# A change to a kernel

A Trainium2 kernel in raw Bass. Each change is traced through the code before it is run; then its result is given, and at the end why.

## The inputs

From the reference program:

~~~python
D_MODEL = 1024
BATCH = 1
SEQ = 512
DEPTH = 1
D_INNER = 2 * D_MODEL
SSD_HEAD_DIM = 64
SSD_HEADS = D_INNER // SSD_HEAD_DIM
SSD_GROUPS = 4
SSD_HEADS_PER_GROUP = SSD_HEADS // SSD_GROUPS
SSD_STATE = 128
CONV_WIDTH = 4
CHUNK = 128
XBC_WIDTH = D_INNER + 2 * SSD_GROUPS * SSD_STATE
DT_MIN = 0.001
DT_MAX = 0.1
POOL_WINDOWS = (2, 4, 8, 16)
POOL_GROUPS = len(POOL_WINDOWS)
POOL_WIDTH = D_MODEL
POOL_GROUP_WIDTH = POOL_WIDTH // POOL_GROUPS
N_BRANCHES = 2
D_FF = 4 * D_MODEL
N_MOD = 6
NORM_EPS = 1e-5
IN_SPLITS = (D_INNER,
             D_INNER + XBC_WIDTH,
             D_INNER + XBC_WIDTH + SSD_HEADS,
             D_INNER + XBC_WIDTH + SSD_HEADS + POOL_WIDTH)
IN_COLS = IN_SPLITS[-1] + N_BRANCHES * D_MODEL
DEPTH_2 = 2
CHUNK_2 = 64
N_META = 16
Q_BLOCK = 128
N_A = max(1, DEPTH_2 // 2)
N_B = DEPTH_2 - N_A
N_HEADS = 8
A_HEAD_DIM = D_MODEL // N_HEADS
A_KV_HEADS = 2
IDX_HEADS = 8
IDX_DIM = 64
TOPK_MAX = 256
A_Q = N_HEADS * A_HEAD_DIM
D_FF_2 = 2816
def setup_inputs(seed=0):
    out = dict(first_inputs(seed))
    for name, value in second_inputs(seed + 1).items():
        if name != "x":
            out[name + "_2"] = value
    return out
def setup_inputs(seed=0):
    import zlib
    import numpy as np
    out = dict(_drawn_inputs(seed))
    spreads = {}
    factors = {'conv_b': 6.65,
     'qn_a_2': 8.0,
     'kn_a_2': 8.0,
     'kn_b_2': 7.225,
     'qn_b_2': 8.0,
     'lam_q1_2': 64.0,
     'lam_k1_2': 64.0,
     'lam_q2_2': 8.0,
     'lam_k2_2': 5.276,
     'conv_b_2': 5.967,
     'subln_b_2': 2.734}
    for name, (base, spread) in spreads.items():
        noise = np.random.default_rng([zlib.crc32(name.encode()), seed]).standard_normal(out[name].shape)
        drawn = base * np.exp(spread * noise) if base else spread * noise
        out[name] = __import__('jax').numpy.asarray(drawn.astype(out[name].dtype))
    for name, factor in factors.items():
        out[name] = (out[name] * factor).astype(out[name].dtype)
    return out
~~~

## The kernel

This version passes the check below. Parts that the changes do not touch are left out, as marked.

~~~python
import math
from contextlib import ExitStack
import numpy as np
import concourse.bass as bass
from concourse import mybir
ALU = mybir.AluOpType
ACT = mybir.ActivationFunctionType
AX_X = mybir.AxisListType.X
F32 = mybir.dt.float32
F32R = mybir.dt.float32r
BF16 = mybir.dt.bfloat16
P = 128
D = 1024
KD = D // P
S = 512
META = 16
T = META + S
TH = T // 2
NT = S // P
BIG = 1e30
REMOVED = -3e38
TOP = 128
D_INNER = 2048
HEADS, HDIM, GROUPS, STATE = 32, 64, 4, 128
HPG = HEADS // GROUPS
GW = HPG * HDIM
XBC = D_INNER + 2 * GROUPS * STATE
NX, NZ = XBC // P, D_INNER // P
# ... lines 29 to 33 left out
PAD = 16
UPW = PAD + S
QH = 8
FF2 = 2816
NF = FF2 // P
# ... lines 39 to 51 left out
TILE = T * 4
TILE1 = S * 4
A_R = 0
A_HH = A_R + KD * TILE
A_HL = A_HH + KD * TILE
A_RING = A_HL + KD * TILE
A_CONST = A_RING + 6 * 4096
A_MISC = A_CONST + 6464
# ... lines 60 to 71 stand in the diff
    nf = np.maximum(n, 1).astype(np.float32)
    large = me + (np.log(nf / np.float32(me)) / np.float32(math.log(128 / me)) * np.float32(nb - me)).astype(np.int32)
    large = np.minimum(large, nb - 1)
    bucket = np.where(rel > 0, nb, 0) + np.where(n < me, n, large)
    oh = (bucket[None, :] == np.arange(32)[:, None]).astype(np.float32)
# ... lines 77 to 82 left out
        self.eng, self.sem, self.n, self.turn = eng, sem, 0, 0
# ... lines 84 to 89 left out
class Linear:
    def __init__(self, plan, groups, src, hi, lo, kts=(8,), cols=P, block1=True, kbase=None):
        self.U0, self.G0 = plan["U"], plan["G"]
        self.groups, self.src, self.hi, self.lo, self.kts, self.cols = groups, src, hi, lo, kts, cols
        self.upg = len(kts)
        self.block1 = block1
        self.kbase = kbase
        self.last = False
        plan["U"] += groups * self.upg
        plan["G"] += groups
def pair_loop(eng, link, lo, hi, body, per=0):
# ... lines 101 to 118 left out
def two_block_program(nc, I, out):
    ctx = ExitStack()
    with ctx:
        sems = {}
        def sem(name):
            if name not in sems:
                sems[name] = ctx.enter_context(nc.semaphore(name))
            return sems[name]
        def at(name, shape, dt, addr):
            return nc.alloc_sbuf_tensor_at(name, shape, dt, offset=BASE + addr)
        PS = ctx.enter_context(nc.psum_tensor("PS", [P, 8, 512], F32))
        def bank(b):
            return PS[:, b, :]
        R = at("resid", [P, KD, T], F32, A_R)
        HH = at("op_hi", [P, KD, T], F32R, A_HH)
        HL = at("op_lo", [P, KD, T], F32R, A_HL)
# ... lines 135 to 144 stand in the diff
        inv_count = at("inv_count", [P, 4, PAD], F32, A_CONST + 3072 + PG * 512 + 256)
        small = at("small", [P, 64], F32, A_CONST + 3072 + PG * 512 + 512)
        assert 3072 + PG * 512 + 768 <= 6464
        rs = at("rstd", [P, T], F32, A_MISC)
        sacc = at("sumsq", [P, T], F32, A_MISC + TILE)
# ... lines 150 to 154 left out
        F = A_F
# ... lines 156 to 160 left out
        A_Z = F + 49664
        zT = at("z", [P, NZ, S], F32, A_Z)
        A_S = A_Z + 32768
        xn = at("x_norm", [P, NT, D], F32, A_HH)
        xnT = at("x_normT", [P, KD, T], F32, A_HL)
        wada = [at(f"w_ada{i}", [P, 8, 512], F32, a)
                for i, a in enumerate((A_Z, A_Z + 16384, A_S + 8320, F + 24576))]
        ADA_FIRST = (2, 3, 0, 1)
        ada_acc = [at(f"ada_acc{i}", [P, 512], F32, A_MISC + (3 + i) * TILE if i < 4 else
                      A_S + 8320 + (i - 4) * 2048 if i < 9 else
# ... lines 171 to 178 stand in the diff
        yo = at("y_tok", [P, GW], F32, A_S + 14336)
        stt_ = at("state", [P, GW], F32, A_S + 16384)
        btok = at("b_tok", [P, P], F32, A_S + 18432)
        dtT = at("dtT", [HEADS, 4, S], F32, A_S + 19200)
        dtok = at("dt_tok", [P, 6, NT, HEADS], F32, A_S + 27392)
# ... lines 184 to 189 stand in the diff
        PHh = at("pool_hi", [P, KD, S], F32R, A_S)
        PHl = at("pool_lo", [P, KD, S], F32R, F)
        FH = at("ff_hi", [P, 16, S], F32R, F)
        FL = at("ff_lo", [P, 16, S], F32R, F + 32768)
        MB = at("bias", [P, QH, T], F32, F)
# ... lines 195 to 239 left out
        GH = at("ff2_hi", [P, NF, T], F32R, F)
        GL = at("ff2_lo", [P, NF, T], F32R, F + NF * TILE)
        uu = [at(f"ff2_u{i}", [P, 2 + T], F32, F + 2 * NF * TILE + i * 2144) for i in range(2)]
        cc = [at(f"ff2_c{i}", [P, T], F32, F + 2 * NF * TILE + 4288 + i * TILE) for i in range(2)]
# ... lines 244 to 249 stand in the diff
            v = w.rearrange("(k p) n -> p k n", p=P)
            def src(g, t, par, j, kt, cols):
                return v[:, 8 * j:8 * j + kt, bass.ds(g * P + col0, cols)]
            return src
        w_in, w_bs, w_bp, w_out = I["w_in"][0], I["w_branch_ssd"][0], I["w_branch_pool"][0], I["w_out"][0]
# ... lines 255 to 257 left out
        def down_src(w, k0):
            v = w.rearrange("(k p) n -> p k n", p=P)
            def src(g, t, par, j, kt, cols):
                return v[:, k0 + 8 * j:k0 + 8 * j + kt, bass.ds(g * P, cols)]
            return src
        def up2_src(w):
            v = w.rearrange("(k p) n -> p k n", p=P)
            def src(g, t, par, j, kt, cols):
                return v[:, :, bass.ds(t * P + par * FF2, cols)]
            return src
        TILES_A = ("i0", "i1", "i2", "i3", "kw", "k0", "q0", "q1", "q2", "q3", "v0", "k1", "q4", "q5", "v1", "q6", "q7")
        def ia_src(g):
            kind, n = TILES_A[g][0], TILES_A[g][1:]
# ... lines 271 to 282 left out
        L = {}
# ... lines 284 to 296 left out
        for half in range(2):
            L[f"oa{half + 1}"] = Linear(plan, KD, down_src(I["w_o_a_2"][0], 4 * half), *((HH, HL), (OAh, OAl))[half],
                                        kts=(4,), block1=False)
        L["f0u"] = Linear(plan, 2 * NF, up2_src(I["w_up_2"][0]), HH, HL, block1=False)
        L["f0d"] = Linear(plan, KD, down_src(I["w_down_2"][0], 0), GH, GL, kts=(8, 8, 6), block1=False)
# ... lines 302 to 308 stand in the diff
            return c % 2, t * l.upg + c // 2
        def unit_of(l, t, par, j):
            return t * (2 * l.upg) + (l.U0 + par * l.upg + j)
        def acc_of(l, par):
            b = 2 * ((l.G0 + par) % 2)
            return PS[:, b:b + 2, :]
        def acc_view(l, par, rows=P):
            a = acc_of(l, par)
            return a[0:rows, 0, :] if l.block1 else a[0:rows, :, 0:TH]
        def halves(ap):
            return ap.rearrange("p (a n) -> p a n", a=2)
        def load(sp, l):
            def body(g, t, par):
                for j, kt in enumerate(l.kts):
                    slot, fills = slot_of(l, t, par, j)
                    sp.wait_ge(sem("w_split"), unit_of(l, t, par, j) + 1)
                    sp.dma_start(wraw[slot][:, 0:kt, 0:l.cols], l.src(g, t, par, j, kt, l.cols)).then_inc(
                        sem(f"w_landed{slot}"), 16)
# ... lines 327 to 331 left out
        def split_hi(act, l, t, par, j, ks=8):
            slot, fills = slot_of(l, t, par, j, 2)
            act.wait_ge(sem(f"w_landed{slot}"), fills * 16 + 16)
            act.wait_ge(sem("units_done"), unit_of(l, t, par, j) + 1)
            act.activation(whi[slot][:, 0:ks, :], wraw[slot][:, 0:ks, :], ACT.Copy).then_inc(sem("w_hi_ready"), 1)
        def split_lo(dve, l, t, par, j, ks=8):
            slot, _ = slot_of(l, t, par, j, 2)
            dve.wait_ge(sem("w_hi_ready"), unit_of(l, t, par, j) + 3)
            dve.tensor_tensor(wlo[slot][:, 0:ks, :], wraw[slot][:, 0:ks, :], whi[slot][:, 0:ks, :].bitcast(F32),
                              ALU.subtract).then_inc(sem("w_split"), 1)
        def evac_loop(act, l, evac, after=None, link=None, per=0, first=0, between=None,
                      start=0, stop=None):
# ... lines 344 to 346 left out
                        act.wait_ge(sem("units_done"), unit_of(l, t, par, j) + 1)
# ... lines 348 to 379 left out
                    body(n + par, n // 2, par, False)
        def evacuated(eng, l, t, par):
            eng.wait_ge(sem("evacuated"), t * 2 + (l.G0 + par + 3))
        def products_of(pe, l, t, par, ready=None):
# ... lines 384 to 390 stand in the diff
                pe.wait_ge(sem("w_split"), unit_of(l, t, par, j) + 3)
                for k in range(kt):
                    kk = 8 * j + k + (l.kbase(2 * t + par) if l.kbase else 0)
                    if ready:
                        pe.wait_ge(sem(ready[0]), ready[1] + kk + 1)
                    for w, x in ((whi, l.hi), (whi, l.lo), (wlo, l.hi)):
                        for h, (c0, cn) in enumerate(cols):
                            last = pe.matmul(a[0:l.cols, h, 0:cn], w[slot][:, k, 0:l.cols], x[:, kk, c0:c0 + cn],
                                             start=(j == 0 and k == 0 and w is whi and x is l.hi),
                                             stop=(j == l.upg - 1 and k == kt - 1 and w is wlo))
                last.then_inc(sem("units_done"), 1)
# ... lines 402 to 414 left out
        NORM = {"n1": (0, 0), "n2": (1, None), "n3": (2, 1), "n4": (3, 2), "n5": (4, 3),
# ... lines 416 to 424 left out
        def norm_root(act, name, c0, eps):
            act.wait_ge(sem("norm_sum"), NORM[name][0] + 1)
            src = bank(6) if c0 else PS[:, 6:8, 0:TH]
            dst = rs[:, META:T] if c0 else halves(rs[:, :])
# ... lines 429 to 503 left out
        def times_c(dve, link, n, k0=0, k1=KD):
            u, slot, fill = (ADA_FIRST[n], n, 1) if n < 4 else (n, n % 2, n // 2)
# ... lines 506 to 516 left out
        def resid_evac(act, name, l, gate=None):
            c0 = META if l.block1 else 0
            def evac(g, t, par):
                act.wait_ge(sem("added"), t * 2 + (ADDED[name] + par + 1))
                dst = et[par][:, c0:T] if l.block1 else halves(et[par][:, :])
                scale = 1.0 if gate is None else modc[:, bass.ds(g + gate, 1)]
                act.activation(dst, acc_view(l, par), ACT.Copy, scale=scale).then_inc(sem("evacuated"), 1)
# ... lines 524 to 529 left out
            act.wait_ge(sem("evacuated"), l.G0 + g + 3)
# ... lines 531 to 539 left out
                dve.wait_ge(sem("units_done"), unit_of(l, t, par, l.upg - 1) + 1)
                dve.tensor_tensor(r, r, acc_view(l, par), ALU.add).then_inc(sem("evacuated"), 1)
# ... lines 542 to 553 left out
        def resid_add(pool, link, name, l, stats=None):
# ... lines 555 to 659 left out
        STEPS = [(i // 4, i % 4) for i in range(16)]
# ... lines 661 to 664 left out
        def _(sp):
# ... lines 666 to 686 left out
            for name, src in (("qn_b_2", I["qn_b_2"]), ("kn_b_2", I["kn_b_2"].rearrange("(o p) -> o p", o=1))):
                r = ROWS[name]
                for half in range(2):
                    sp.dma_start(prow[r % P:r % P + 1, r // P, half * 64:half * 64 + 64], src).then_inc(
# ... lines 691 to 693 left out
            sp.dma_start(inv_count[:], I["const_inv_count"]).then_inc(sem("small_in"), 16)
            sp.dma_start(cst[:, 0:1], I["dt_bias"].rearrange("o h -> h o")).then_inc(sem("small_in"), 16)
            sp.dma_start(cst[:, 1:2], I["a_log"].rearrange("o h -> h o")).then_inc(sem("small_in"), 16)
            sp.dma_start(dskip[:], I["d_skip"].to_broadcast([P, HEADS])).then_inc(sem("small_in"), 16)
            def head_rows(j):
                sp.wait_ge(sem("hn_rec"), 4 + j + 1)
                sp.dma_start(head_scratch[4 + j], head_ms[:]).then_inc(sem("hn_rows"), 16)
                sp.wait_ge(sem("hn_rows"), 64 + 16 * (j + 1))
                for n in range(4):
                    for hd in range(2):
                        src = bass.AP(head_scratch.tensor, (4 + j) * 32 * 132 + (2 * n + hd) * 132,
                                      [[0, 64], [8 * 132, 4], [1, 132]])
                        sp.dma_start(sqB[n][64 * hd:64 * hd + 64, :].rearrange("p (q n) -> p q n", q=4), src).then_inc(
                            sem("hn_bc"), 16)
            def head_rows_A(b):
                sp.wait_ge(sem("hn_rec"), b + 1)
                sp.dma_start(head_scratch[b], head_msA[:]).then_inc(sem("hn_rows"), 16)
                sp.wait_ge(sem("hn_rows"), 16 * (b + 1))
# ... lines 712 to 718 stand in the diff
                            head_rows_A(("ia", 12, "ia", 14, "oa1", 1, "oa1", 4).index(g) // 2)
                        sp.wait_ge(sem("w_split"), l.U0 + g + 1)
                        slot = (l.U0 + g) % 2
                        src = l.src(g, 0, 0, 0, l.kts[0], P)
                        sp.dma_start(wraw[slot][:, 0:l.kts[0], 0:72 if (name, g) == ("ia", 4) else P], src).then_inc(
                            sem(f"w_landed{slot}"), 16)
# ... lines 725 to 728 left out
                for g in range(24):
                    if g >= 8 and (g - 8) % 6 == 0:
                        head_rows((g - 8) // 6)
                    sp.wait_ge(sem("w_split"), l.U0 + g + 1)
                    slot = (l.U0 + g) % 2
                    sp.dma_start(wraw[slot][:], qkv_src(g)).then_inc(sem(f"w_landed{slot}"), 16)
                head_rows(3)
            for t in range(NT):
                sp.wait_ge(sem("out_ready"), t + 1)
                sp.dma_start(out[0, t * P:(t + 1) * P, :], otok[:, t, :]).then_inc(sem("out_written"), 16)
            sp.wait_ge(sem("out_written"), 16 * NT)
        @block.gpsimd
        def _(pool):
# ... lines 742 to 744 left out
            pool.sem_inc(sem("w_split"), 2)
            for b in range(2):
                pool.memset(ub[b][:, 0:4], 0.0).then_inc(sem("conv_pad"), 1)
            for n in range(12):
                u, slot = (ADA_FIRST[n], n) if n < 4 else (n, n % 2)
                if n >= 4:
# ... lines 751 to 756 stand in the diff
                    pool.wait_ge(sem("ssd_x"), i + 1)
                    if i == 0:
                        pool.wait_ge(sem("small_in"), 64)
                    dsk = dskip[:, g * HPG:(g + 1) * HPG].unsqueeze(2).to_broadcast([P, HPG, HDIM])
                    x3 = xsb[:].rearrange("p (h d) -> p h d", h=HPG)
                    pool.tensor_tensor(x3, x3, dsk, ALU.mult).then_inc(sem("ssd_skip"), 1)
                if i == 16:
                    pool.wait_ge(sem("ssd_out"), 16)
                    pool.memset(up[:, :, 0:PAD], 0.0).then_inc(sem("pool_pad"), 1)
                j = i - 5
                if 0 <= j < 16:
# ... lines 768 to 774 stand in the diff
                    sq = acc if j % 4 == 0 else sqt
                    link(pool.tensor_tensor(zT[:, j, :], zT[:, j, :], xbc[:, j, :], ALU.mult))
                    if j % 4 == 0:
                        pool.tensor_tensor(acc[:, 0:S], zT[:, j, :], zT[:, j, :], ALU.mult).then_inc(sem("gn_sq"), 1)
                    else:
                        link(pool.tensor_tensor(sqt[:, 0:S], zT[:, j, :], zT[:, j, :], ALU.mult))
                        pool.tensor_tensor(acc[:, 0:S], acc[:, 0:S], sqt[:, 0:S], ALU.add).then_inc(sem("gn_sq"), 1)
                    pool.wait_ge(sem("gn_sq"), j + 1)
            for k in range(KD):
                w = k // 2
                pool.wait_ge(sem("evacuated"), L["u"].G0 + k + 3)
# ... lines 786 to 790 left out
                for s in range(w + 1):
                    dst = et[s % 2]
# ... lines 793 to 796 left out
                pool.tensor_tensor(up[:, k, PAD:UPW], src[:, PAD:UPW], up[:, k, PAD:UPW], ALU.subtract).then_inc(
# ... lines 798 to 872 left out
        def _(act):
# ... lines 874 to 876 left out
            act.sem_inc(sem("evacuated"), 2)
# ... lines 878 to 913 left out
            def conv_in(g, t, par):
                act.wait_ge(sem("conv_done"), t * 2 + par + 1)
                act.wait_ge(sem("conv_out"), t * 2 + par + 1)
                act.activation(ca[par][:], acc_view(L["xbc"], par), ACT.Identity, scale=pcol("conv_w", 3 * NX + g),
                               bias=pcol("conv_b", g))
                act.activation(ub[par][:, 4:4 + S], acc_view(L["xbc"], par), ACT.Copy).then_inc(sem("evacuated"), 1)
            def conv_silu(g, t, par):
                act.wait_ge(sem("conv_done"), t * 2 + par + 2)
                act.activation(tile_of(xbc, g - 1), ca[1 - par][:], ACT.Silu).then_inc(sem("conv_out"), 1)
            def dt_in(g, t, par):
                act.wait_ge(sem("small_in"), 64)
                act.activation(dtT[:, 0, :], acc_view(L["dt"], par, HEADS), ACT.Identity, bias=cst[:, 0:1]).then_inc(
                    sem("evacuated"), 1)
            evac_loop(act, L["dt"], dt_in)
            act.wait_ge(sem("evacuated"), L["dt"].G0 + 3)
            act.activation(dtT[:, 1, :], dtT[:, 0, :], ACT.Abs).then_inc(sem("dt_act"), 1)
            act.activation(cst[:, 2:3], cst[:, 1:2], ACT.Exp).then_inc(sem("dt_act"), 1)
            act.wait_ge(sem("dt_act"), 2)
            act.activation(dtT[:, 1, :], dtT[:, 1, :], ACT.Exp, scale=-1.0).then_inc(sem("dt_act"), 1)
            def dt_steps(g):
                sums = bank(5)[:, 0:256]
                if g == 1:
                    act.wait_ge(sem("dt_u"), 1)
                    act.activation(dtT[:, 3, :], dtT[:, 2, :], ACT.Ln).then_inc(sem("dt_act"), 1)
                elif g == 4:
                    act.wait_ge(sem("dt_trans"), 1)
                    act.activation(dtok[:, 0:2, :, :].rearrange("p a t h -> p (a t h)"), bank(6)[:, 0:256],
                                   ACT.Copy).then_inc(sem("dt_tok"), 1)
                elif g == 6:
                    act.wait_ge(sem("dt_sums"), 1)
                    act.activation(dtok[:, 2:4, :, :].rearrange("p a t h -> p (a t h)"), sums, ACT.Copy).then_inc(
# ... lines 945 to 950 stand in the diff
            evac_loop(act, L["xbc"], conv_in, lambda g, t, par: (g, t, par) != (0, 0, 0) and conv_silu(g, t, par),
                      first=8, between=dt_steps, stop=8)
            evac_loop(act, L["xbc"], conv_in, conv_silu, start=8)
            conv_silu(NX, NX // 2, 0)
# ... lines 955 to 984 stand in the diff
                    if gg >= 2:
                        act.wait_ge(sem("y_v"), 4 * (gg - 1))
                    act.activation((rs if gg % 2 == 0 else vt[1])[:, 0:S], bank(7), ACT.Sqrt, scale=1.0 / GW,
                                   bias=eps_col(EPS1)).then_inc(sem("gn_std"), 1)
                if i >= 17:
                    for j in (2 * i - 34, 2 * i - 33):
                        act.wait_ge(sem("y_v"), j + 1)
                        act.activation(YH[:, j, :], zT[:, j, :], ACT.Copy).then_inc(sem("y_hi"), 1)
            for j in (14, 15):
                act.wait_ge(sem("y_v"), j + 1)
                act.activation(YH[:, j, :], zT[:, j, :], ACT.Copy).then_inc(sem("y_hi"), 1)
            act.wait_ge(sem("y_ready"), 16)
            evac_loop(act, L["gates"], lambda g, t, par: act.activation(
                tile_of(zT, g), acc_view(L["gates"], par), ACT.Sigmoid).then_inc(sem("evacuated"), 1))
            def branch_evac(name):
                def evac(g, t, par):
                    act.wait_ge(sem("added"), t * 2 + (ADDED[name] + par + 1))
                    act.activation(et[par][:, 0:S], acc_view(L[name], par), ACT.Copy).then_inc(sem("evacuated"), 1)
                return evac
            act.wait_ge(sem("pooled"), KD)
            evac_loop(act, L["bs"], branch_evac("bs"), lambda g, t, par: act.activation(
                tile_of(HH[:, :, META:T], g), tile_of(up[:, :, PAD:UPW], g), ACT.Copy).then_inc(sem("pooled_hi"), 1))
            act.wait_ge(sem("added"), ADDED["bs"] + KD + 2)
            for g in range(KD):
                l = L["pw"]
                act.wait_ge(sem("units_done"), l.U0 + g + 1)
                if g >= 2:
                    act.wait_ge(sem("pw_ready"), g - 1)
                act.activation(et[g % 2][:, 0:S], acc_view(l, g % 2), ACT.Copy,
                               scale=pcol("pool_scale", g)).then_inc(sem("evacuated"), 1)
                act.wait_ge(sem("evacuated"), l.G0 + g + 3)
# ... lines 1016 to 1028 left out
                    act.activation(et[par][:, 0:S], acc_view(l, par), ACT.Relu).then_inc(sem("evacuated"), 1)
# ... lines 1030 to 1049 left out
                act.wait_ge(sem("units_done"), l.U0 + g + 1)
# ... lines 1051 to 1054 left out
                    act.activation(halves(iq[:, g, :]), src, ACT.Copy).then_inc(sem("evacuated"), 1)
                elif name == "kw":
                    act.activation(halves(kwt[0:72, :]), src, ACT.Copy).then_inc(sem("evacuated"), 1)
                elif name[0] == "v":
                    act.wait_ge(sem("ki_ready"), 1)
                    act.activation(halves(rs[:, :]), src, ACT.Copy).then_inc(sem("evacuated"), 1)
# ... lines 1061 to 1065 left out
                    act.activation(halves(sq[:, :]), src, ACT.Square).then_inc(sem("evacuated"), 1)
                split_hi(act, l, g // 2, g % 2, 0, split_ks(l, g))
            def index_relu(i):
                for h in range(QH):
# ... lines 1070 to 1073 left out
                    act.activation(like(rl[m % 4][:, 0:TT[i][2]], i), idx_view(i, h % 2), ACT.Relu,
                                   scale=64 ** -0.5).then_inc(sem("idx_relu"), 1)
            def values_outA(kv):
# ... lines 1077 to 1079 left out
                act.activation(vtokA[0:META, 4, kv, :], PS[0:META, 7, 0:P], ACT.Copy,
                               scale=r_tokA[0:META, 4:5]).then_inc(sem("vA"), 1)
# ... lines 1082 to 1112 left out
            def head_hiA(h):
                act.wait_ge(sem("oA_tr"), h + 1)
                dst = HH[:, h, :] if h < 4 else OAh[:, h - 4, :]
# ... lines 1116 to 1164 left out
                act.wait_ge(sem("units_done"), l.U0 + g + 1)
# ... lines 1166 to 1172 left out
                        sem("evacuated"), 1)
# ... lines 1174 to 1195 left out
                act.wait_ge(sem("units_done"), l.U0 + g + 1)
                src = PS[:, 0:2, 0:TH]
                if n is None:
                    act.activation(halves((sqt if hd else rs)[:, :]), src, ACT.Copy).then_inc(sem("evacuated"), 1)
# ... lines 1200 to 1205 left out
                    act.activation(halves(sqB[n][:, :]), src, ACT.Square).then_inc(sem("evacuated"), 1)
# ... lines 1207 to 1241 left out
            def values_out(j):
                for hd in range(2):
                    act.wait_ge(sem("vB_trans"), 2 * j + hd + 1)
                    for t in range(4):
                        act.activation(vtok[:, t, hd, :], PS[:, 2 + hd, t * P:(t + 1) * P], ACT.Copy,
                                       scale=r_tok[:, t:t + 1])
                    act.activation(vtok[0:META, 4, hd, :], PS[0:META, 6 + hd, 0:P], ACT.Copy,
                                   scale=r_tok[0:META, 4:5]).then_inc(sem("vB"), 1)
            def head_hi(h):
                act.wait_ge(sem("oB_tr"), h + 1)
                for a, c0, cn in O_PARTS:
                    ins = act.activation(QHh[:, h, c0:c0 + cn], PS[:, o_bank(h) + a, 0:cn], ACT.Copy,
                                         scale=small[:, 4:5])
                ins.then_inc(sem("oB_hi"), 1)
            for g in range(4):
                project_out(g)
                if g == 1:
                    act.wait_ge(sem("norm_sum"), NORM["n5"][0] + 1)
                    act.wait_ge(sem("B_set"), 3)
                    act.activation(r_tok[0:META, 4:5], PS[0:META, 6, 140:141], ACT.Sqrt, scale=1.0 / D,
                                   bias=small[0:META, 1:2])
                    act.activation(r_tok[:, 0:4], PS[:, 6, 136:140], ACT.Sqrt, scale=1.0 / D,
                                   bias=eps_col(EPS2)).then_inc(sem("norm_std"), 1)
# ... lines 1265 to 1312 left out
        def _(pe):
# ... lines 1314 to 1351 left out
            def dt_steps(g):
                a_tok = dtok[:, 1, :, :].rearrange("p t h -> p (t h)")
                if g == 4:
                    pe.wait_ge(sem("dt_done"), 1)
                    for a in range(2):
                        for t in range(NT):
                            last = pe.transpose(bank(6)[:, (a * NT + t) * HEADS:(a * NT + t + 1) * HEADS],
                                                dtT[:, a, t * P:(t + 1) * P], ident[0:HEADS, 0:HEADS])
                    last.then_inc(sem("dt_trans"), 1)
# ... lines 1361 to 1374 stand in the diff
                    cs = slice(c * P, (c + 1) * P)
                    if i:
                        pe.wait_ge(sem("ssd_x"), i)
                        pe.wait_ge(sem("ssd_m"), i)
                    if i >= 10 and (i - 10) % 4 == 0:
                        pe.wait_ge(sem("gn_std"), (i - 10) // 4 + 1)
                    pe.matmul(bank(6)[:, 0:P], bT[:, g, cs], cT[:, g, cs], start=True, stop=True)
                    pe.transpose(bank(6)[:, P:2 * P], bT[:, g, cs], ident)
# ... lines 1383 to 1388 stand in the diff
                        pe.wait_ge(sem("ssd_yT"), i - 1)
# ... lines 1390 to 1410 stand in the diff
                    for h in range(HPG):
                        last = pe.matmul(bank(1)[:, h * HDIM:(h + 1) * HDIM], mT[:, h, :],
                                         xdt[:, h * HDIM:(h + 1) * HDIM], start=True, stop=True)
# ... lines 1414 to 1449 left out
            def projectA(g):
# ... lines 1451 to 1453 left out
                slot = (l.U0 + g) % 2
                pe.wait_ge(sem("evacuated"), l.G0 + g + (1 if 1 <= g <= 6 else 2))
                pe.wait_ge(sem("w_split"), l.U0 + g + 3)
# ... lines 1457 to 1464 left out
                last.then_inc(sem("units_done"), 1)
            def partA(f):
                l = L["oa1"]
                slot = (l.U0 + f) % 2
                pe.wait_ge(sem("evacuated"), l.G0 + f + 2)
                pe.wait_ge(sem("w_split"), l.U0 + f + 3)
# ... lines 1471 to 1478 left out
                last.then_inc(sem("units_done"), 1)
            def head_squaresA(s):
                b = NORM_SLOT[s]
                tiles = NORM_TILES[b]
                dst = PS[0:32, 6 if b else 3, 0:132]
                pe.wait_ge(sem("evacuated"), L["ia"].G0 + max(TILES_A.index(name) for name, _ in tiles) + 3)
# ... lines 1485 to 1496 left out
                pe.wait_ge(sem("evacuated"), L["ia"].G0 + TILES_A.index(f"v{kv}") + 3)
# ... lines 1498 to 1519 left out
            def logitsA(n):
# ... lines 1521 to 1529 left out
                for i in BATCH[b]:
                    q0, nq, _, _ = TT[i]
                    parts = [lgA_parts(b, i, hp) for hp in range(2)]
                    for a in range(len(parts[0])):
                        for hp in range(2):
                            dst, c0, cn = parts[hp][a]
# ... lines 1536 to 1576 left out
                    pe.wait_ge(sem("evacuated"), L["ia"].G0 + 19)
# ... lines 1578 to 1622 left out
                    pe.wait_ge(sem("evacuated"), L["ia"].G0 + 7)
# ... lines 1624 to 1646 left out
            pe.wait_ge(sem("evacuated"), L["oa2"].G0 + 2)
# ... lines 1648 to 1655 left out
                pe.wait_ge(sem("evacuated"), l.G0 + g + 2)
                pe.wait_ge(sem("w_split"), l.U0 + g + 3)
# ... lines 1658 to 1665 left out
                last.then_inc(sem("units_done"), 1)
            def head_squares(j):
                pe.wait_ge(sem("evacuated"), L["qkv"].G0 + 6 * j + 6)
# ... lines 1669 to 1679 left out
            def logitsB(j, b, m):
# ... lines 1681 to 1687 left out
                for i in BATCH[b]:
                    q0, nq, _, _ = TT[i]
                    parts = [lgB_parts(b, i, hp) for hp in range(2)]
                    for a in range(len(parts[0])):
                        for hp in range(2):
                            rows = slice(64 * hp, 64 * hp + 64)
                            dst, c0, cn = parts[hp][a]
# ... lines 1695 to 1698 left out
            def turn_probs(j, b):
                for hp in range(2):
# ... lines 1701 to 1708 left out
                    for i in BATCH[b]:
# ... lines 1710 to 1713 left out
                        dst = (PS[0:META, 4 + hp, 0:P] if i == 4 else PS[0:META, 2 + hp, 256:272] if i == 0 else
# ... lines 1715 to 1733 left out
                pe.wait_ge(sem("evacuated"), L["qkv"].G0 + 6 * j + 8)
# ... lines 1735 to 1800 left out
            for t in range(NT):
                pe.wait_ge(sem("added"), ADDED["f1d"] + KD + 2)
# ... lines 1803 to 1807 left out
                last.then_inc(sem("out_trans"), 1)
        @block.vector
        def _(dve):
            link = Link(dve, sem("dve_link"))
# ... lines 1812 to 1819 stand in the diff
            dve.reciprocal(small[:, 28:32], small[:, 28:32]).then_inc(sem("x_rstd"), 1)
            for n in range(1, 4):
                times_c(dve, link, n)
            for u in range(2):
                dve.wait_ge(sem("w_hi_ready"), u + 1)
                cn = P if u else L["dt"].cols
                dve.tensor_tensor(wlo[u][:, :, 0:cn], wraw[u][:, :, 0:cn], whi[u][:, :, 0:cn].bitcast(F32),
                                  ALU.subtract).then_inc(sem("w_split"), 1)
# ... lines 1828 to 1835 left out
            for k in range(KD + 1):
# ... lines 1837 to 1839 left out
                if k:
                    dve.wait_ge(sem("h_hi"), k)
                    dve.tensor_tensor(HL[:, k - 1, META:T], xnT[:, k - 1, META:T],
                                      HH[:, k - 1, META:T].bitcast(F32), ALU.subtract).then_inc(sem("h_ready"), 1)
            def conv(g, t, par):
                evacuated(dve, L["xbc"], t, par)
                dve.wait_ge(sem("conv_out"), t * 2 + par + 1)
# ... lines 1847 to 1893 left out
            def by_head(ap):
                return ap.rearrange("p (h d) -> p h d", h=HPG)
            for i in range(24):
                if i < 16:
                    g, c = STEPS[i]
                    hs = slice(g * HPG, (g + 1) * HPG)
                    def per_head(ap, width=HDIM):
                        return ap[:, hs].unsqueeze(2).to_broadcast([P, HPG, width])
                    dve.wait_ge(sem("ssd_x"), i + 1)
                    dve.tensor_tensor(by_head(xdt[:]), by_head(bank(7)), per_head(dtok[:, 0, c, :]),
# ... lines 1904 to 1924 stand in the diff
                    link(dve.tensor_tensor(xsb[:], xsb[:], bank(1), ALU.add))
                    if c > 0:
                        link(dve.tensor_tensor(by_head(yo[:]), by_head(bank(5)), per_head(dtok[:, 4, c, :]), ALU.mult))
# ... lines 1928 to 1933 stand in the diff
                    dve.wait_ge(sem("gn_std"), gg + 1)
                    link(dve.reciprocal(rg, rg))
                    for j in range(4 * gg, 4 * gg + 4):
                        dve.scalar_tensor_tensor(zT[:, j, :], zT[:, j, :], pcol("ssd_norm_w", j), rg, ALU.mult,
                                                 ALU.mult).then_inc(sem("y_v"), 1)
                if i >= 17:
                    for j in (2 * i - 34, 2 * i - 33):
                        dve.wait_ge(sem("y_hi"), j + 1)
                        dve.tensor_tensor(YL[:, j, :], zT[:, j, :], YH[:, j, :].bitcast(F32), ALU.subtract).then_inc(
                            sem("y_ready"), 1)
            for j in (14, 15):
                dve.wait_ge(sem("y_hi"), j + 1)
                dve.tensor_tensor(YL[:, j, :], zT[:, j, :], YH[:, j, :].bitcast(F32), ALU.subtract).then_inc(
                    sem("y_ready"), 1)
            post_loop(dve, L["gates"])
            def pooled_lo(g, t, par):
                dve.wait_ge(sem("pooled_hi"), t * 2 + par + 1)
                dve.tensor_tensor(tile_of(HL[:, :, META:T], g), tile_of(up[:, :, PAD:UPW], g),
                                  tile_of(HH[:, :, META:T].bitcast(F32), g), ALU.subtract).then_inc(
                                      sem("pooled_ready"), 1)
            post_loop(dve, L["bs"], after=pooled_lo)
            for g in range(KD):
                dve.wait_ge(sem("pw_hi"), g + 1)
                dve.tensor_tensor(PHl[:, g, :], et[g % 2][:, 0:S], PHh[:, g, :].bitcast(F32), ALU.subtract).then_inc(
# ... lines 1958 to 2022 left out
            def row_maxesA(n):
                d, b = STEPS_A[n]
                for hp in range(2):
# ... lines 2026 to 2029 left out
                    for i in BATCH[b]:
# ... lines 2031 to 2034 left out
                        bias = msb[n % 2][hp][:, 0:nk] if i else bias_of(h, 0)
# ... lines 2036 to 2061 left out
            def head_loA(h):
                dve.wait_ge(sem("oA_hi"), h + 1)
                hi, lo = (HH[:, h, :], HL[:, h, :]) if h < 4 else (OAh[:, h - 4, :], OAl[:, h - 4, :])
# ... lines 2065 to 2070 left out
                dve.wait_ge(sem("units_done"), l.U0 + f + 1)
                dve.tensor_tensor(r, r, PS[:, 0:2, 0:TH], ALU.add).then_inc(sem("evacuated"), 1)
# ... lines 2073 to 2080 left out
            dve.wait_ge(sem("evacuated"), L["ia"].G0 + 7)
# ... lines 2082 to 2126 left out
                dve.wait_ge(sem("units_done"), l.U0 + g + 1)
                dve.tensor_tensor(r, r, acc_view(l, g % 2), ALU.add).then_inc(sem("evacuated"), 1)
# ... lines 2129 to 2321 left out
~~~

## The check

Each version is built for the chip and then run in the instruction-level simulator with its race detector on. The run must end, and the outputs must be finite and agree with the reference within bounds. A version can fail by a data race, a semaphore race, a deadlock, NaN or inf, wrong values, a read of memory that it has not written, or a refusal by the build. The simulator fills memory that was never written with NaN and refuses most reads of bytes that still belong to an earlier tile.

## Change 1, to the kernel above

~~~diff
--- before.py
+++ after.py
@@ -60,12 +60,11 @@
 A_F = A_MISC + 7 * TILE
 def const_arrays():
     i = np.arange(P)
-    c = np.zeros((P, 5, P), np.float32)
+    c = np.zeros((P, 4, P), np.float32)
     c[:, 0] = np.eye(P)
     c[:, 1] = i[:, None] <= i[None, :]
     c[:, 2] = (i[:, None] // 64) == (i[None, :] // 64)
     c[:, 3] = 1.0
-    c[:, 4] = np.where(i[:, None] > i[None, :], -BIG, 0.0)
     rel = np.arange(REL) - (T - 1)
     nb, me = 16, 8
     n = np.abs(rel)
@@ -135,10 +134,8 @@
         wraw = [at(f"w_raw{i}", [P, 8, P], F32, A_RING + i * 4096) for i in range(2)]
         whi = [at(f"w_hi{i}", [P, 8, P], F32R, A_RING + 8192 + i * 4096) for i in range(2)]
         wlo = [at(f"w_lo{i}", [P, 8, P], F32R, A_RING + 16384 + i * 4096) for i in range(2)]
-        mats = at("mats", [P, 5, P], F32, A_CONST)
+        mats = at("mats", [P, 4, P], F32, A_CONST)
         ident, tri, bdiag, ones = (mats[:, i, :] for i in range(4))
-        identb = at("identb", [P, P], BF16, A_CONST + 2560)
-        maskb = at("maskb", [P, P], BF16, A_CONST + 2816)
         PC = at("param_cols", [P, PG * P], F32, A_CONST + 3072)
         modc = at("mod_cols", [P, 48], F32, A_CONST + 3072 + PG * 512)
         aff = at("aff_cols", [P, 16], F32, A_CONST + 3072 + PG * 512 + 192)
@@ -171,8 +168,8 @@
                       A_MISC + (6, 3, 4)[i - 9] * TILE) for i in range(12)]
         ub = [at(f"conv_in{i}", [P, 4 + S], F32, A_S + i * 2080) for i in range(2)]
         ca = [at(f"conv_acc{i}", [P, S], F32, A_S + 4160 + i * 2048) for i in range(2)]
-        segb = at("seg", [P, HPG, P], F32, A_S)
-        mT = at("mT", [P, HPG, P], F32, A_S + 4096)
+        decay = [at(f"decay{i}", [P, HPG, P], F32, A_S + i * 4096) for i in range(2)]
+        mT = at("mT", [P, HPG, P], F32, A_MISC + 3 * TILE)
         xdt = at("xdt", [P, GW], F32, A_S + 8192)
         xdec = at("xdec", [P, GW], F32, A_S + 10240)
         xsb = at("x_tok", [P, GW], F32, A_S + 12288)
@@ -184,6 +181,8 @@
         wdt = at("dt_decay", [P, NT, HEADS], F32, A_S + 30464)
         dskip = at("d_skip", [P, HEADS], F32, A_S + 30976)
         cst = at("dt_consts", [HEADS, 4], F32, A_S + 31104)
+        ncs = at("neg_sums", [P, NT, HEADS], F32, A_S + 31136)
+        cbm = [at(f"cb_masked{i}", [P, P], F32, A_S + 31648 + i * 512) for i in range(2)]
         YH = at("y_hi", [P, NZ, S], F32R, A_S)
         YL = at("y_lo", [P, NZ, S], F32R, F)
         up = at("u_pool", [P, KD, UPW], F32, F + 32768)
@@ -244,6 +243,7 @@
         assert F + 2 * NF * TILE + 4288 + 2 * TILE <= 212832
         otok = at("out_tok", [P, NT, D], F32, F)
         scratch = nc.dram_tensor("bias_scratch", (P, QH, ROWL), F32, kind="Internal").ap()
+        sums_scratch = nc.dram_tensor("sums_scratch", (HEADS, S), F32, kind="Internal").ap()
         head_scratch = nc.dram_tensor("head_scratch", (8, 32, 132), F32, kind="Internal").ap()
         plan = {"U": 0, "G": 0}
         def wsrc(w, col0, rows=P):
@@ -302,7 +302,7 @@
         L["qkv"] = Linear(plan, 24, lambda g, t, par, j, kt, cols: qkv_src(g), None, None, block1=False)
         L["ob"] = Linear(plan, KD, wsrc(I["w_o_b_2"][0], 0), QHh, QHl, block1=False)
         L["f1u"] = Linear(plan, 2 * NF, up2_src(I["w_up_2"][1]), HH, HL, block1=False)
-        L["f1d"] = Linear(plan, KD, down_src(I["w_down_2"][1], 0), GH, GL, kts=(8, 8, 6), block1=False)
+        L["f1d"] = Linear(plan, KD, down_src(I["w_down_2"][1], 0), GH, GL, kts=(8, 8, 6))
         L["f1d"].last = True
         def slot_of(l, t, par, j, ahead=0):
             c = l.U0 + par * l.upg + j + ahead
@@ -384,7 +384,7 @@
             pe.wait_ge(sem("evacuated"), t * 2 + (l.G0 + par + 1))
             a = acc_of(l, par)
             cols = [(META, S)] if l.block1 else [(0, TH), (TH, TH)]
-            if l.hi is not HH and l.block1:
+            if l.hi is not HH and l.hi is not GH and l.block1:
                 cols = [(0, S)]
             for j, kt in enumerate(l.kts):
                 slot, _ = slot_of(l, t, par, j)
@@ -712,7 +712,28 @@
                 for n, (_, sq) in enumerate(NORM_TILES[b]):
                     src = bass.AP(head_scratch.tensor, b * 32 * 132 + n * 132, [[0, P], [8 * 132, 4], [1, 132]])
                     sp.dma_start(sq[:, :].rearrange("p (q n) -> p q n", q=4), src).then_inc(sem("hn_bc"), 16)
+            def decay_rows(i):
+                g, c = STEPS[i]
+                if i < 2:
+                    sp.wait_ge(sem("cs_out"), 16)
+                    sp.wait_ge(sem("conv_out"), NX + 2)
+                else:
+                    sp.wait_ge(sem("ssd_m"), i - 1)
+                src = bass.AP(sums_scratch.tensor, g * HPG * S + c * P, [[0, P], [S, HPG], [1, P]])
+                sp.dma_start(decay[i % 2][:], src).then_inc(sem("decay_in"), 16)
             for name, l in L.items():
+                if name == "z":
+                    for g in range(l.groups):
+                        sp.wait_ge(sem("w_split"), l.U0 + g + 1)
+                        slot = (l.U0 + g) % 2
+                        sp.dma_start(wraw[slot][:], l.src(g, 0, 0, 0, 8, P)).then_inc(sem(f"w_landed{slot}"), 16)
+                        if g == 3:
+                            decay_rows(0)
+                            decay_rows(1)
+                        if g >= 3:
+                            decay_rows(g - 1)
+                    decay_rows(15)
+                    continue
                 if name in ("ia", "oa1"):
                     for g in range(l.groups):
                         if (name, g) in (("ia", 12), ("ia", 14), ("oa1", 1), ("oa1", 4)):
@@ -751,6 +772,8 @@
                     pool.wait_ge(sem("ada_acc"), max(4, n - 1))
                 pool.dma_start(wada[slot][:], I["w_ada"][0].rearrange("(k p) n -> p k n", p=P)[:, :, u * 512:u * 512 + 512]
                                ).then_inc(sem(f"ada_in{slot}"), 16)
+            pool.wait_ge(sem("dt_row"), 1)
+            pool.dma_start(sums_scratch, dtT[:, 2, :]).then_inc(sem("cs_out"), 16)
             for i in range(24):
                 if i < 16:
                     g, c = STEPS[i]
@@ -768,7 +791,7 @@
                     g = j // 4
                     if j % 4 == 0:
                         pool.wait_ge(sem("ssd_yT"), 4 * g + 4)
-                        pool.wait_ge(sem("evacuated"), L["z"].G0 + 4 * g + 6)
+                        pool.wait_ge(sem("z_silu"), 4 * g + 4)
                         acc = sacc if g % 2 == 0 else vt[0]
                         if g >= 2:
                             pool.wait_ge(sem("gn_sum"), g - 1)
@@ -945,6 +968,8 @@
                         sem("dt_tok"), 1)
                     act.activation(dtok[:, 4:6, :, :].rearrange("p a t h -> p (a t h)"), sums, ACT.Exp).then_inc(
                         sem("dt_tok"), 1)
+                    act.activation(ncs[:].rearrange("p t h -> p (t h)"), sums[:, 0:P], ACT.Copy, scale=-1.0)
+                    act.activation(dtT[:, 2, :], bank(4)[0:HEADS, :], ACT.Copy).then_inc(sem("dt_row"), 1)
                 elif g == 7:
                     act.wait_ge(sem("dt_diff"), 1)
                     act.activation(wdt[:], wdt[:], ACT.Exp).then_inc(sem("dt_tok"), 1)
@@ -955,30 +980,37 @@
             for i in range(24):
                 if i < 16:
                     g, c = STEPS[i]
+                    d = decay[i % 2]
+                    act.wait_ge(sem("decay_in"), 16 * (i + 1))
+                    for h in range(HPG):
+                        hh = g * HPG + h
+                        last = act.activation(d[:, h, :], d[:, h, :], ACT.Exp, bias=ncs[:, c, hh:hh + 1])
+                    last.then_inc(sem("ssd_exp"), 1)
                     act.wait_ge(sem("ssd_a"), i + 1)
                     act.activation(btok[:], bank(6)[:, P:2 * P], ACT.Copy).then_inc(sem("ssd_b"), 1)
                     if i:
                         act.wait_ge(sem("ssd_out"), i)
                     act.activation(xsb[:], bank(7), ACT.Copy).then_inc(sem("ssd_x"), 1)
+                if i < 16:
+                    l, g = L["z"], i
+                    dst = zT[:, i, :]
+                else:
+                    l, g = L["u"], i - 16
+                    dst = up[:, i - 16, PAD:UPW]
+                    if i == 16:
+                        act.wait_ge(sem("pool_pad"), 1)
+                act.wait_ge(sem("units_done"), l.U0 + g + 1)
+                act.activation(dst, acc_view(l, g % 2), ACT.Copy).then_inc(sem("evacuated"), 1)
+                split_hi(act, l, g // 2, g % 2, 0)
                 if 1 <= i <= 16:
                     g, c = STEPS[i - 1]
                     act.wait_ge(sem("ssd_t"), i)
                     act.activation(xbc[:, 4 * g:4 * g + 4, c * P:(c + 1) * P],
                                    bank(3).rearrange("p (t n) -> p t n", t=4), ACT.Copy).then_inc(sem("ssd_yT"), 1)
-                if i < 16:
-                    act.wait_ge(sem("ssd_seg"), i + 1)
-                    act.activation(segb[:], segb[:], ACT.Exp).then_inc(sem("ssd_exp"), 1)
-                if i < 16:
-                    l, g = L["z"], i
-                    dst, f = zT[:, i, :], ACT.Silu
-                else:
-                    l, g = L["u"], i - 16
-                    dst, f = up[:, i - 16, PAD:UPW], ACT.Copy
-                    if i == 16:
-                        act.wait_ge(sem("pool_pad"), 1)
-                act.wait_ge(sem("units_done"), l.U0 + g + 1)
-                act.activation(dst, acc_view(l, g % 2), f).then_inc(sem("evacuated"), 1)
-                split_hi(act, l, g // 2, g % 2, 0)
+                if i < 16 and i % 4 == 3:
+                    act.wait_ge(sem("evacuated"), L["z"].G0 + i + 3)
+                    for j in range(i - 3, i + 1):
+                        act.activation(zT[:, j, :], zT[:, j, :], ACT.Silu).then_inc(sem("z_silu"), 1)
                 if i >= 9 and (i - 9) % 4 == 0:
                     gg = (i - 9) // 4
                     act.wait_ge(sem("gn_sum"), gg + 1)
@@ -1361,14 +1393,16 @@
                 elif g == 5:
                     pe.wait_ge(sem("dt_tok"), 1)
                     pe.matmul(bank(5)[:, 0:P], tri, a_tok, start=True, stop=True)
-                    pe.matmul(bank(5)[:, P:2 * P], ones, a_tok, start=True, stop=True).then_inc(sem("dt_sums"), 1)
+                    pe.matmul(bank(5)[:, P:2 * P], ones, a_tok, start=True, stop=True)
+                    for t in range(NT):
+                        last = pe.matmul(bank(4)[0:HEADS, t * P:(t + 1) * P], dtok[:, 1, t, :], tri, start=True, stop=True)
+                    last.then_inc(sem("dt_sums"), 1)
             products(pe, L["xbc"], None, 6, dt_steps)
             for n in range(4, 12):
                 modulation(n)
             pe.wait_ge(sem("mod_ready"), 2)
             pe.wait_ge(sem("dt_tok"), 4)
             pe.wait_ge(sem("conv_out"), NX + 2)
-            pe.wait_ge(sem("masks"), 2)
             for i in range(24):
                 if i < 16:
                     g, c = STEPS[i]
@@ -1383,6 +1417,10 @@
                     for t in range(4):
                         last = pe.transpose(bank(7)[:, t * P:(t + 1) * P], xsT[:, 4 * g + t, cs], ident)
                     last.then_inc(sem("ssd_a"), 1)
+                if i < 16:
+                    products_of(pe, L["z"], i // 2, i % 2)
+                else:
+                    products_of(pe, L["u"], (i - 16) // 2, i % 2)
                 if 1 <= i <= 16:
                     pe.wait_ge(sem("ssd_out"), i)
                     if i >= 2:
@@ -1390,21 +1428,6 @@
                     for t in range(4):
                         last = pe.transpose(bank(3)[:, t * P:(t + 1) * P], yo[:, t * P:(t + 1) * P], ident)
                     last.then_inc(sem("ssd_t"), 1)
-                if i < 16:
-                    for q in range(2):
-                        pe.matmul(bank(4 + q).rearrange("p (h n) -> p h n", h=4), identb[:],
-                                  maskb[:].unsqueeze(1).to_broadcast([P, 4, P]), start=True, stop=False,
-                                  skip_group_check=True)
-                        for h in range(4):
-                            hh = g * HPG + 4 * q + h
-                            last = pe.matmul(bank(4 + q)[:, h * P:(h + 1) * P],
-                                             dtok[:, 1, c, hh:hh + 1].to_broadcast([P, P]), tri, start=False,
-                                             stop=(h == 3), skip_group_check=True)
-                    last.then_inc(sem("ssd_segps"), 1)
-                if i < 16:
-                    products_of(pe, L["z"], i // 2, i % 2)
-                else:
-                    products_of(pe, L["u"], (i - 16) // 2, i % 2)
                 if i < 16:
                     pe.wait_ge(sem("ssd_m"), i + 1)
                     pe.wait_ge(sem("ssd_b"), i + 1)
@@ -1812,8 +1835,6 @@
             dve.sem_inc(sem("conv_out"), 2)
             dve.sem_inc(sem("conv_done"), 2)
             dve.wait_ge(sem("mats_in"), 16)
-            dve.tensor_copy(identb[:], ident).then_inc(sem("masks"), 1)
-            dve.tensor_copy(maskb[:], mats[:, 4, :]).then_inc(sem("masks"), 1)
             dve.wait_ge(sem("c_ready"), 1)
             times_c(dve, link, 0)
             dve.wait_ge(sem("x_std"), 1)
@@ -1904,21 +1925,15 @@
                                       ALU.mult).then_inc(sem("ssd_xd"), 1)
                     dve.tensor_tensor(by_head(xdec[:]), by_head(bank(7)), per_head(wdt[:, c, :]),
                                       ALU.mult).then_inc(sem("ssd_xd"), 1)
-                    dve.wait_ge(sem("ssd_segps"), i + 1)
-                    dve.tensor_tensor(segb[:], PS[:, 4:6, :].rearrange("p b (h n) -> p (b h) n", n=P),
-                                      per_head(dtok[:, 2, c, :], P), ALU.subtract).then_inc(sem("ssd_seg"), 1)
+                    link(dve.tensor_tensor(cbm[i % 2][:], bank(6)[:, 0:P], tri, ALU.mult))
                     dve.wait_ge(sem("ssd_exp"), i + 1)
-                    dve.tensor_tensor(mT[:], segb[:], bank(6)[:, 0:P].unsqueeze(1).to_broadcast([P, HPG, P]),
-                                      ALU.mult).then_inc(sem("ssd_m"), 1)
+                    dve.scalar_tensor_tensor(mT[:], decay[i % 2][:], 1.0,
+                                             cbm[i % 2][:].unsqueeze(1).to_broadcast([P, HPG, P]), ALU.min,
+                                             ALU.mult).then_inc(sem("ssd_m"), 1)
                 l_, g_ = (L["z"], i) if i < 16 else (L["u"], i - 16)
                 split_lo(dve, l_, g_ // 2, g_ % 2, 0)
                 if i < 16:
                     dve.wait_ge(sem("ssd_bd"), i + 1)
-                    if c == 0:
-                        link(dve.tensor_copy(stt_[:], bank(4)))
-                    elif c < 3:
-                        link(dve.tensor_tensor(by_head(stt_[:]), by_head(stt_[:]), per_head(dtok[:, 5, c, :]), ALU.mult))
-                        link(dve.tensor_tensor(stt_[:], stt_[:], bank(4), ALU.add))
                     if i:
                         dve.wait_ge(sem("ssd_t"), i)
                     dve.wait_ge(sem("ssd_skip"), i + 1)
@@ -1928,6 +1943,11 @@
                         dve.tensor_tensor(yo[:], yo[:], xsb[:], ALU.add).then_inc(sem("ssd_out"), 1)
                     else:
                         dve.tensor_copy(yo[:], xsb[:]).then_inc(sem("ssd_out"), 1)
+                    if c == 0:
+                        link(dve.tensor_copy(stt_[:], bank(4)))
+                    elif c < 3:
+                        link(dve.tensor_tensor(by_head(stt_[:]), by_head(stt_[:]), per_head(dtok[:, 5, c, :]), ALU.mult))
+                        link(dve.tensor_tensor(stt_[:], stt_[:], bank(4), ALU.add))
                 if i >= 9 and (i - 9) % 4 == 0:
                     gg = (i - 9) // 4
                     rg = (rs if gg % 2 == 0 else vt[1])[:, 0:S]
~~~

### Trace

1. Hunks in order.
- `mats` goes from 5 to 4 planes; `identb` and `maskb` disappear.
- `segb` is replaced by `decay[0..1]` at A_S and A_S+4096. `mT` moves to A_MISC+3*TILE. New `ncs` and `cbm[0..1]` sit at A_S+31136 and A_S+31648.
- New DRAM `sums_scratch` (32,512).
- `f1d` becomes `block1`; `products_of` gets a GH exception.
- SP: `decay_rows`, an unrolled `z` load, semaphores `cs_out` and `decay_in`.
- Pool: DMA of `dtT[:,2,:]` to DRAM; waits on `z_silu`.
- ACT: `ncs`, `dt_row`, per-head Exp, delayed Silu, reordered loop.
- PE: cumulative sums into bank 4; segment matmuls and the `masks` wait removed; products moved earlier.
- DVE: `cbm`, fused min/mult into `mT`, state update after `ssd_out`.

2. Constants. `mats` now needs 4*512=2048 bytes below PC at 3072. Both `masks` increments and the one printed `masks` wait go together. `tri` is plane 1 and stays. Closed.

3. Addresses. TILE=2112. A_MISC=3*16896+24576+6464=81728 and F=96512. A_S=F+49664+32768=178944. `cst` ends at 31120; `ncs` covers 31136..31648; `cbm` covers 31648..32672. The end is 211616, below the 212832 used by the kernel's own assert. `mT` has 4096 bytes inside tiles 3 and 4 (4224 bytes). `ada_acc` 10 and 11 used those tiles; PE waits `mod_ready` 2 before the `ssd_a` that leads to `mT`. The declarations of `et`, `vt` and `sqt` are left out, so their overlap cannot be settled. Pool's printed `et` writes come after its 24-trip loop.

4. Does `f1d` address correctly? `cols` becomes [(16,512)], GH holds T=528 columns, and the output is 512 fp32, one bank. `acc_view` takes `a[0:rows,0,:]`, and `resid_evac` uses c0=META. `resid_add` is left out. The final output needs only the 512 sequence columns. Nothing printed fails.

5. Are the sums right? PE: `pe.matmul(bank(4)[0:HEADS, ...], dtok[:,1,t,:], tri)` gives for each head sum over p<=n, an inclusive cumulative sum. `dt_sums` sits on the last matmul, and ACT reads bank 4 after waiting `dt_sums`. The DRAM read starts at g*8*512+c*128 with steps [0,128],[512,8],[1,128], which gives `decay[p,h,l]=cs[h,l]`. `ncs[:,c,hh]` supplies -cs at the partition. The Exp argument is cs[l]-cs[s], correct for l>=s; `cbm` zeroes the rest.

6. Can the unmasked half overflow? For l<s the argument is positive and might pass 88, so Exp might give inf. `ALU.min` with 1.0 turns that into 1, and `cbm` holds 0 there, so `mT` is 0. An intermediate inf in `decay` is possible, but the draws of `dt_bias` and `a_log` are not printed. It is only a possibility.

7. Is `ncs` read on ACT without a wait? Its instruction precedes the one with `dt_row`. ScalarE is strict FIFO. `dt_row` releases Pool's DMA, which gives `cs_out`, then SP, `decay_in` and ACT. Ordered through the chain.

8. `decay` before its first write: `ub` and `ca` occupied A_S..A_S+8256. `decay_rows(0)` waits `conv_out` >= 26, being 2 plus 24 `conv_silu`, the last reader. Trip i>=2 waits `ssd_m` >= i-1, which means trip i-2 has read `decay[i%2]`. Buffer reuse is safe.

9. Deadlock on SP? The load of z3 needs `w_split` >= U0+4, done at the end of xbc. `decay_rows(2)` then needs `ssd_m` 1, from trip 0, which needs decay 0 (already issued). The z4 load needs the trip 0 split of z2, already loaded. In the middle: trip 7 splits z9; before z9 comes `decay_rows(7)`, needing `ssd_m` 6 from trip 5. Last: `decay_rows(15)` needs `ssd_m` 14 (trip 13), and u0 is first split in trip 14. No cycle.

10. `decay_in` counts. At g==3 SP runs `decay_rows(0)` then `decay_rows(1)`. Both wait only `cs_out` 16 and `conv_out` 26, already met when the second begins. Both issue `sp.dma_start(decay[i % 2][:], src).then_inc(sem("decay_in"), 16)` on one semaphore. Nothing makes the second wait for the first. ACT trip 0 has `act.wait_ge(sem("decay_in"), 16 * (i + 1))`, so 16. Question: can 16 be reached without DMA 0 finished? The Trainium skill's DMA page says each of up to 16 engines posts its own +1 and that completion is not FIFO per issuing engine. It states that two DMAs in flight sharing one semaphore can satisfy a wait for the first with the second's increments. With 128 partitions k is 16, so 15 from DMA 0 plus 1 from DMA 1 meet the wait while DMA 0 still writes. The fault stands.

11. Does it persist? `decay_rows(2)` waits `ssd_m` 1, which depends on DMA 0 only, by intent. DMA 1 may still be in flight, so DMA 2 can contribute to the wait for 32. At trip i, DMAs i and i+1 can overlap. The last wait, 256, is the total. The passing semaphores differ: `w_landed{slot}` is split per slot with each refill behind `w_split`; `small_in` is waited at the printed 64; `hn_rows` is waited before the next DMA. `decay_in` lacks both forms of protection.

12. Moved state update. `ssd_out` now fires before the read of bank 4 and the write of `stt_`. PE in the next trip reaches its state-side matmuls after `pe.wait_ge(sem("ssd_m"), i + 1)`, and that increment follows the DVE state update in program order on a FIFO engine. The exact lines 1414 onward are left out, but the printed wait precedes them. `xsb` is not used by the update. `mT` reuse is behind `ssd_bd`, waited in the prior trip. Closed.

13. Bank and engine checks. DVE reads bank 6 for `cbm` after `ssd_x`, which follows ACT's `btok` read, so ACT and DVE do not collide there. PE overwrites it only after `ssd_m`. `scalar_tensor_tensor` has both tensors in SBUF from partition 0. `link` stands between the `cbm` write and read.

14. Silu. ACT waits `evacuated` z.G0+i+3 (for i=3, G0+6: the two seeds plus four tiles), then makes four `z_silu`. Pool waits 4g+4: at i=5 it needs 4, given at ACT trip 3; at i=17 it needs 16, given at trip 15. YH later overlays `decay`, `ncs` and `cbm`, but ACT trip 16 waits `ssd_t` 16, behind `ssd_out` 16. Closed.

15. Weighing. The first fault met is `decay_in`: the wait for 16 in SSD trip 0 can be met by increments of two unordered DMAs, structurally on every schedule. The associated data hazard is a consequence of it. An inf inside `decay` ranks below, since it depends on unseen draws and is clamped. The forecast is a semaphore race reported on `decay_in`. The remaining doubt is whether the detector treats two DMAs from one queue as ordered.

Verdict before the run: it fails with a semaphore race (chance of passing: 22 in 100).

### Result

The version produced NaN or inf.

~~~text
NonfiniteError: dt.float32@decay0_98_set:[[1024, 128], [1, 128]]_acted has 21 nonfinite elements, 0.128173828125%
~~~

## Trying a fix

The message names `decay0`, float32. Its pattern, 128 partitions at step 1024 with 128 columns, is one head's plane; 21 of 16384 elements give the 0.128173828125%. The per-head Exp writes such a plane with argument cs[l]-cs[s], `ncs` being the bias. The sums fall with l, so for l<s the argument is positive and past about 88 gives inf. Step 6 saw that possibility, but `ALU.min` acts only after the Exp output is stored. The new Exp line set it off. A repair can bound the argument at 0 before Exp. ScalarE can form relu(cs[s]-cs[l]), with `dtok[:, 2]` as bias, then Exp with scale -1.0, without another engine's pass or a new buffer. Separately, step 10's shared `decay_in` needs one count per buffer, so it is mended too.

~~~diff
--- before.py
+++ after.py
@@ -182,5 +182,4 @@
         dskip = at("d_skip", [P, HEADS], F32, A_S + 30976)
         cst = at("dt_consts", [HEADS, 4], F32, A_S + 31104)
-        ncs = at("neg_sums", [P, NT, HEADS], F32, A_S + 31136)
         cbm = [at(f"cb_masked{i}", [P, P], F32, A_S + 31648 + i * 512) for i in range(2)]
         YH = at("y_hi", [P, NZ, S], F32R, A_S)
@@ -721,5 +720,5 @@
                     sp.wait_ge(sem("ssd_m"), i - 1)
                 src = bass.AP(sums_scratch.tensor, g * HPG * S + c * P, [[0, P], [S, HPG], [1, P]])
-                sp.dma_start(decay[i % 2][:], src).then_inc(sem("decay_in"), 16)
+                sp.dma_start(decay[i % 2][:], src).then_inc(sem(f"decay_in{i % 2}"), 16)
             for name, l in L.items():
                 if name == "z":
@@ -969,5 +968,4 @@
                     act.activation(dtok[:, 4:6, :, :].rearrange("p a t h -> p (a t h)"), sums, ACT.Exp).then_inc(
                         sem("dt_tok"), 1)
-                    act.activation(ncs[:].rearrange("p t h -> p (t h)"), sums[:, 0:P], ACT.Copy, scale=-1.0)
                     act.activation(dtT[:, 2, :], bank(4)[0:HEADS, :], ACT.Copy).then_inc(sem("dt_row"), 1)
                 elif g == 7:
@@ -982,9 +980,12 @@
                     g, c = STEPS[i]
                     d = decay[i % 2]
-                    act.wait_ge(sem("decay_in"), 16 * (i + 1))
+                    act.wait_ge(sem(f"decay_in{i % 2}"), 16 * (i // 2 + 1))
                     for h in range(HPG):
                         hh = g * HPG + h
-                        last = act.activation(d[:, h, :], d[:, h, :], ACT.Exp, bias=ncs[:, c, hh:hh + 1])
-                    last.then_inc(sem("ssd_exp"), 1)
+                        last = act.activation(d[:, h, :], d[:, h, :], ACT.Relu, scale=-1.0,
+                                              bias=dtok[:, 2, c, hh:hh + 1])
+                    last.then_inc(sem("ssd_arg"), 1)
+                    act.wait_ge(sem("ssd_arg"), i + 1)
+                    act.activation(d[:], d[:], ACT.Exp, scale=-1.0).then_inc(sem("ssd_exp"), 1)
                     act.wait_ge(sem("ssd_a"), i + 1)
                     act.activation(btok[:], bank(6)[:, P:2 * P], ACT.Copy).then_inc(sem("ssd_b"), 1)
~~~

The Relu output is never negative, so Exp stays between 0 and 1, and for l>=s its value is unchanged up to rounding. `ssd_arg` orders the in-place pair, and `ssd_exp` still counts once a trip. Each `decay_in` semaphore has eight DMAs, each refill issued after the previous wait. The net gain is two semaphore names. The main risk is a second fault that the early stop hid, likely in overlaps over `mT` or in the `f1d` path. Chance of passing: 77 in 100.

The patched version passed the check.

The run confirms that the bounded argument removes the overflow and that nothing it hid fails; the patched version was not run on a chip. The patch cures the fault. It adds one in-order wait on ACT per trip and an Exp over all eight heads, and gives up only the negated copy `ncs`. `ALU.min` with 1.0 is now unneeded. The split of `decay_in` was never run alone, so it is not proven needed.

## Why change 1 failed

The rule comes from the message (`_acted`): the simulator rejects a nonfinite element when an activation produces it, even if a later instruction would clamp it.

In the starting kernel `maskb` put -BIG into the places with l < s in PSUM before the Exp; the change removed it.

On a chip, fp32 arithmetic turns inf into min 1, then times 0, so likely only the checker objects to this inf.

The trace in hindsight. Step 6 named the cause, then set it aside: "It is only a possibility", with step 15 adding that it is clamped. The removed `c[:, 4] = np.where(i[:, None] > i[None, :], -BIG, 0.0)` and the new `ALU.min` with 1.0 both pointed at it: the first had kept the half with l < s out of Exp's range, and the second has an effect only on Exp values above 1. That the sums fall with l rests on left-out lines that make `dtok[:, 1]`. The sums run over up to 127 steps, so an average of 0.7 per step suffices; the draws themselves are not printed.

Steps 10 and 11 found a real hazard under the DMA page: the increments of the second DMA are ordered neither after the wait for 16 nor after those of the first. Step 15 wrongly ranked it as the first fault met. No run shows whether the detector would flag it, since the patched version gives each buffer its own semaphore together with the other repair.

Step 7 holds: `ncs` is written just before the ACT instruction that carries `dt_row`, and its reader waits through the semaphore chain from there. The patched version relies on the same pattern where `last.then_inc(sem("ssd_arg"), 1)` stands for all eight activations of the loop.

To carry over. When a change replaces a mask applied before Exp with a clamp or zero multiply after it, bound the Exp argument over the masked half too, since this check rejects an inf at the activation that makes it.
